# A change to a kernel

A Trainium2 kernel in Tile. Each change is traced through the code before it is run; then its result is given, and at the end why.

## The reference

~~~python
import numpy as np
def setup_inputs():
    batch, seq, dim = 16, 512, 1024
    num_loras = 8
    return {
        "x": np.random.randn(batch, seq, dim).astype(np.float32),
        "router_weights": np.random.randn(dim, num_loras).astype(np.float32),
    }
def reference(x: np.ndarray, router_weights: np.ndarray) -> np.ndarray:
    logits = np.matmul(x, router_weights)
    exp_logits = np.exp(logits - np.max(logits, axis=-1, keepdims=True))
    return (exp_logits / np.sum(exp_logits, axis=-1, keepdims=True)).astype(np.float32)
import numpy as _np_drawn
_drawn = setup_inputs
def setup_inputs():
    _np_drawn.random.seed(160462276)
    return _drawn()
~~~

## The kernel

This version passes the check below.

~~~python
from contextlib import ExitStack
import concourse.bass as bass
import concourse.tile as tile
from concourse import bass_utils, mybir
from concourse.masks import make_identity
from concourse._compat import with_exitstack
@with_exitstack
def kernel_body(
    ctx: ExitStack,
    tc: tile.TileContext,
    x: bass.AP,
    router_weights: bass.AP,
    out: bass.AP,
):
    nc = tc.nc
    P = 128
    B, S, D = x.shape
    D2, N = router_weights.shape
    assert D2 == D
    M = B * S
    KO = D // P
    J = M // P
    x_rows = x.rearrange("b s d -> (b s) d").rearrange("(p j) d -> p j d", p=P)
    out_rows = out.rearrange("b s n -> (b s) n").rearrange("(p j) n -> p j n", p=P)
    fp32 = mybir.dt.float32
    bf16 = mybir.dt.bfloat16
    Exp = mybir.ActivationFunctionType.Exp
    X = mybir.AxisListType.X
    ALU = mybir.AluOpType
    LOADS = [1, 1, 2] + [4] * 14 + [2, 1, 1]
    GROUPS = [8] * 7 + [4, 2, 1, 1]
    assert sum(LOADS) == J and sum(GROUPS) == J
    STORES = {6: (0, 56), len(GROUPS) - 1: (56, J)}
    const = ctx.enter_context(tc.tile_pool(name="const", bufs=1))
    xpool = ctx.enter_context(tc.tile_pool(name="x", bufs=1))
    xtp = ctx.enter_context(tc.tile_pool(name="xT", bufs=4))
    sm = ctx.enter_context(tc.tile_pool(name="sm", bufs=2))
    psum_t = ctx.enter_context(tc.tile_pool(name="psum_t", bufs=4, space=bass.MemoryType.PSUM))
    psum_l = ctx.enter_context(tc.tile_pool(name="psum_l", bufs=3, space=bass.MemoryType.PSUM))
    x_of = []
    with tc.manual_schedule():
        identity = const.tile([P, P], bf16)
        w_f32 = const.tile([P, KO, N], fp32)
        w_bf = const.tile([P, KO, N], bf16)
        outv = const.tile([P, J, N], fp32)
        nc.sync.dma_start(
            out=w_f32[:],
            in_=router_weights.rearrange("(ko ki) n -> ki ko n", ki=P),
        )
        j0 = 0
        for i, r in enumerate(LOADS):
            xb = xpool.tile([P, r, D], bf16, name=f"x_{i}", tag=f"x_{i}")
            nc.gpsimd.dma_start(out=xb[:], in_=x_rows[:, j0:j0 + r, :])
            x_of += [(xb, k) for k in range(r)]
            j0 += r
            if i == 0:
                make_identity(nc, identity)
        nc.vector.tensor_copy(out=w_bf[:], in_=w_f32[:])
        group_of = [(g, k) for g, n in enumerate(GROUPS) for k in range(n)]
        first = [sum(GROUPS[:g]) for g in range(len(GROUPS))]
        logits = {}
        pend = None
        def project(j, xT):
            g, k = group_of[j]
            if k == 0:
                logits[g] = psum_l.tile([P, GROUPS[g], N], fp32, name="lg")
            for ko in range(KO):
                nc.tensor.matmul(
                    logits[g][:, k, :],
                    lhsT=xT[:, ko, :],
                    rhs=w_bf[:, ko, :],
                    start=(ko == 0),
                    stop=(ko == KO - 1),
                )
            if k == GROUPS[g] - 1:
                softmax(g)
        def softmax(g):
            n, a = GROUPS[g], first[g]
            lg = logits.pop(g)
            mx = sm.tile([P, n, 1], fp32, name="mx")
            nc.vector.reduce_max(mx[:, :, 0], lg[:], axis=X)
            ex = sm.tile([P, n, N], fp32, name="ex")
            nc.vector.tensor_tensor(
                out=ex[:], in0=lg[:], in1=mx[:].broadcast_to([P, n, N]), op=ALU.subtract
            )
            ev = sm.tile([P, n, N], fp32, name="ev")
            nc.scalar.activation(ev[:], ex[:], func=Exp)
            ssum = sm.tile([P, n, 1], fp32, name="ssum")
            nc.vector.reduce_sum(ssum[:, :, 0], ev[:], axis=X)
            inv = sm.tile([P, n, 1], fp32, name="inv")
            nc.vector.reciprocal(inv[:], ssum[:])
            nc.vector.tensor_tensor(
                out=outv[:, a:a + n, :], in0=ev[:], in1=inv[:].broadcast_to([P, n, N]), op=ALU.mult
            )
            if g in STORES:
                lo, hi = STORES[g]
                nc.sync.dma_start(out=out_rows[:, lo:hi, :], in_=outv[:, lo:hi, :])
        for j in range(J):
            xb, k = x_of[j]
            pt = psum_t.tile([P, KO, P], bf16, name="pt")
            for ko in range(KO):
                nc.tensor.transpose(pt[:, ko, :], xb[:, k, ko * P:(ko + 1) * P], identity[:])
            xT = xtp.tile([P, KO, P], bf16, name="xT")
            nc.vector.tensor_copy(out=xT[:], in_=pt[:])
            if pend is not None:
                project(*pend)
            pend = (j, xT)
        project(*pend)
_INS = ['x', 'router_weights']
_OUTS = [((16, 512, 8), 'float32')]
def kernel(**inputs):
    import numpy as _np
    import concourse.bacc as _bacc
    import concourse.tile as _tile
    from concourse import mybir as _mybir
    from concourse.bass_utils import run_bass_kernel_spmd as _run
    nc = _bacc.Bacc("TRN2", target_bir_lowering=False, num_devices=1)
    arrays, args = {}, []
    for name in _INS:
        a = _np.ascontiguousarray(inputs[name])
        if a.dtype.kind in "iu":
            a = a.astype(_np.int64)
        arrays[f"in_{name}_dram"] = a
        args.append(nc.dram_tensor(f"in_{name}_dram", a.shape, _mybir.dt.from_np(a.dtype), kind="ExternalInput").ap())
    for i, (shape, dtype) in enumerate(_OUTS):
        dt = _mybir.dt.from_np(_np.dtype(dtype))
        args.append(nc.dram_tensor(f"out_{i}_dram", shape, dt, kind="ExternalOutput").ap())
    with _tile.TileContext(nc) as tc:
        kernel_body(tc, *args)
    r = _run(nc, [arrays], core_ids=[0])
    got = tuple(r.results[0][f"out_{i}_dram"] for i in range(len(_OUTS)))
    return got[0]
~~~

## The check

Each version is built for the chip and then run in the instruction-level simulator with its race detector on. The run must end, and the outputs must be finite and agree with the reference within bounds. A version can fail by a data race, a semaphore race, a deadlock, NaN or inf, wrong values, a read of memory that it has not written, or a refusal by the build. The simulator fills memory that was never written with NaN and refuses most reads of bytes that still belong to an earlier tile. Tile gives a tile its slot at its first write; tiles of one tag take their slots in the order in which the code first writes them, while other ready work may be reordered; a deadlock over slots is found when the kernel is built.

## Change 1, to the kernel above

~~~diff
--- before.py
+++ after.py
@@ -1,8 +1,8 @@
+import copy
 from contextlib import ExitStack
 import concourse.bass as bass
 import concourse.tile as tile
 from concourse import bass_utils, mybir
-from concourse.masks import make_identity
 from concourse._compat import with_exitstack
 @with_exitstack
 def kernel_body(
@@ -27,85 +27,339 @@
     Exp = mybir.ActivationFunctionType.Exp
     X = mybir.AxisListType.X
     ALU = mybir.AluOpType
-    LOADS = [1, 1, 2] + [4] * 14 + [2, 1, 1]
-    GROUPS = [8] * 7 + [4, 2, 1, 1]
-    assert sum(LOADS) == J and sum(GROUPS) == J
-    STORES = {6: (0, 56), len(GROUPS) - 1: (56, J)}
-    const = ctx.enter_context(tc.tile_pool(name="const", bufs=1))
-    xpool = ctx.enter_context(tc.tile_pool(name="x", bufs=1))
-    xtp = ctx.enter_context(tc.tile_pool(name="xT", bufs=4))
-    sm = ctx.enter_context(tc.tile_pool(name="sm", bufs=2))
-    psum_t = ctx.enter_context(tc.tile_pool(name="psum_t", bufs=4, space=bass.MemoryType.PSUM))
-    psum_l = ctx.enter_context(tc.tile_pool(name="psum_l", bufs=3, space=bass.MemoryType.PSUM))
-    x_of = []
-    with tc.manual_schedule():
-        identity = const.tile([P, P], bf16)
-        w_f32 = const.tile([P, KO, N], fp32)
-        w_bf = const.tile([P, KO, N], bf16)
-        outv = const.tile([P, J, N], fp32)
-        nc.sync.dma_start(
-            out=w_f32[:],
-            in_=router_weights.rearrange("(ko ki) n -> ki ko n", ki=P),
-        )
-        j0 = 0
+    LOADS = [4] * 13 + [2, 2, 2] + [1] * 5
+    PIECES = [4, 2, 2]
+    G = 8
+    TRIPS = 29
+    LOOP_T = 2 * TRIPS
+    ALONE = 3
+    DONE = 56
+    assert sum(LOADS) == J - 1 and sum(PIECES) == KO
+    VN, SN = 5, 3
+    place = [16640]
+    def sb(name, shape, dtype):
+        size = mybir.dt.size(dtype)
+        for n in shape[1:]:
+            size *= n
+        at = place[0]
+        place[0] = -(-(at + size) // 64) * 64
+        return nc.alloc_sbuf_tensor_at(name, shape, dtype, offset=at).ap()
+    def ps(name, shape, dtype):
+        return nc.alloc_psum_tensor(name, shape, dtype).ap()
+    with tc.tile_critical():
+        X_AT = place[0]
+        xa = sb("x_all", [P, J, D], bf16)
+        x_f32 = sb("x_f32", [P, LOADS[0], D], fp32)
+        identity = sb("identity", [P, P], bf16)
+        ident = sb("ident", [P, P], fp32)
+        w8 = sb("w8", [KO, P, N], fp32)
+        w_bf = sb("w_bf", [P, KO, N], bf16)
+        outv = sb("outv", [P, J, N], fp32)
+        filler = sb("filler", [P, 512], bf16)
+        xTv = [sb(f"xTv{i}", [P, VN, P], bf16) for i in range(2)]
+        xTs = [sb(f"xTs{i}", [P, SN, P], bf16) for i in range(2)]
+        xTz = [sb(f"xTz{i}", [P, n, P], bf16) for i, n in enumerate(PIECES)]
+        mx = [sb(f"mx{i}", [P, G, 1], fp32) for i in range(2)]
+        ex = [sb(f"ex{i}", [P, G, N], fp32) for i in range(2)]
+        ev = [sb(f"ev{i}", [P, G, N], fp32) for i in range(2)]
+        ssum = [sb(f"ssum{i}", [P, G, 1], fp32) for i in range(2)]
+        inv = [sb(f"inv{i}", [P, G, 1], fp32) for i in range(2)]
+        low = sb("low", [P, ALONE], fp32)
+        ev3 = sb("ev3", [P, ALONE, N], fp32)
+        sum3 = sb("sum3", [P, ALONE, 1], fp32)
+        inv3 = sb("inv3", [P, ALONE, 1], fp32)
+        LG_AT = 0x2000000
+        lg = ps("lg", [P, 2, G, 64], fp32)
+        ptv = [ps(f"ptv{i}", [P, 8, P], bf16) for i in range(2)]
+        pts = [ps(f"pts{i}", [P, 8, P], bf16) for i in range(2)]
+        spare = ps("spare", [P, 512], fp32)
+        extra = ps("extra", [P, 8, 64], fp32)
+        sem = tc.alloc_semaphore
+        s_f = [sem(f"s_f{i}") for i in range(2)]
+        s_w = sem("s_w")
+        s_ld = [sem(f"s_ld{i}") for i in range(len(LOADS))]
+        s_z = [sem(f"s_z{i}") for i in range(len(PIECES))]
+        s_cast = sem("s_cast")
+        s_m = sem("s_m")
+        s_d = sem("s_d")
+        s_id = sem("s_id")
+        s_idb = sem("s_idb")
+        s_fill = sem("s_fill")
+        s_wt = sem("s_wt")
+        s_wb = sem("s_wb")
+        s_xr = sem("s_xr")
+        s_tv = sem("s_tv")
+        s_ts = sem("s_ts")
+        s_cv = [sem(f"s_cv{i}") for i in range(2)]
+        s_cs = [sem(f"s_cs{i}") for i in range(2)]
+        s_zt = [sem(f"s_zt{i}") for i in range(len(PIECES))]
+        s_zc = [sem(f"s_zc{i}") for i in range(len(PIECES))]
+        s_p = sem("s_p")
+        s_ex = sem("s_ex")
+        s_ev = sem("s_ev")
+        s_low = sem("s_low")
+        s_e3 = sem("s_e3")
+        s_out = sem("s_out")
+        s_st = [sem(f"s_st{i}") for i in range(2)]
+        first = [sum(LOADS[:i]) for i in range(len(LOADS))]
+        load_of = [i for i, r in enumerate(LOADS) for _ in range(r)]
+        cols = [sum(PIECES[:i]) for i in range(len(PIECES))]
+        sp = nc.sync
+        for i in range(2):
+            sp.dma_start(
+                out=x_f32[:, 2 * i:2 * i + 2, :], in_=x_rows[:, 2 * i:2 * i + 2, :]
+            ).then_inc(s_f[i], 16)
+        for k in range(LOADS[0]):
+            sp.wait_ge(s_cast, k + 1).then_inc(s_xr, 1)
+        for i in range(1, len(LOADS)):
+            n = min(LOADS[i], LOOP_T + 1 - first[i])
+            if n > 0:
+                sp.wait_ge(s_ld[i], 16).then_inc(s_xr, n)
+        sp.wait_ge(s_z[0], 16)
+        sp.wait_ge(s_out, DONE // G)
+        sp.dma_start(out=out_rows[:, 0:DONE, :], in_=outv[:, 0:DONE, :]).then_inc(s_st[0], 16)
+        sp.wait_ge(s_out, DONE // G + 2)
+        sp.dma_start(out=out_rows[:, DONE:J, :], in_=outv[:, DONE:J, :]).then_inc(s_st[1], 16)
+        for s in s_st:
+            sp.wait_ge(s, 16)
         for i, r in enumerate(LOADS):
-            xb = xpool.tile([P, r, D], bf16, name=f"x_{i}", tag=f"x_{i}")
-            nc.gpsimd.dma_start(out=xb[:], in_=x_rows[:, j0:j0 + r, :])
-            x_of += [(xb, k) for k in range(r)]
-            j0 += r
-            if i == 0:
-                make_identity(nc, identity)
-        nc.vector.tensor_copy(out=w_bf[:], in_=w_f32[:])
-        group_of = [(g, k) for g, n in enumerate(GROUPS) for k in range(n)]
-        first = [sum(GROUPS[:g]) for g in range(len(GROUPS))]
-        logits = {}
-        pend = None
-        def project(j, xT):
-            g, k = group_of[j]
-            if k == 0:
-                logits[g] = psum_l.tile([P, GROUPS[g], N], fp32, name="lg")
-            for ko in range(KO):
-                nc.tensor.matmul(
-                    logits[g][:, k, :],
-                    lhsT=xT[:, ko, :],
-                    rhs=w_bf[:, ko, :],
-                    start=(ko == 0),
-                    stop=(ko == KO - 1),
+            if i:
+                nc.gpsimd.dma_start(
+                    out=xa[:, first[i]:first[i] + r, :], in_=x_rows[:, first[i]:first[i] + r, :]
+                ).then_inc(s_ld[i], 16)
+            if i == 2:
+                nc.gpsimd.memset(ident, 0.0).then_inc(s_m, 1)
+                nc.gpsimd.wait_ge(s_m, 1)
+                nc.gpsimd.affine_select(
+                    out=ident, in_=ident, compare_op=ALU.not_equal, fill=1.0, base=0,
+                    pattern=[[-1, P]], channel_multiplier=1,
+                ).then_inc(s_id, 1)
+                nc.gpsimd.memset(filler, 0.5).then_inc(s_fill, 1)
+        for i, n in enumerate(PIECES):
+            c = slice(cols[i] * P, (cols[i] + n) * P)
+            nc.gpsimd.dma_start(out=xa[:, J - 1, c], in_=x_rows[:, J - 1, c]).then_inc(s_z[i], 16)
+        pe = nc.tensor
+        r_x = [pe.alloc_register(f"rx{c}") for c in range(KO)]
+        r_l = pe.alloc_register("rl")
+        for c, r in enumerate(r_x):
+            pe.reg_mov(r, X_AT + D * 2 + c * P * 2 + (P - 1) * 2)
+        pe.reg_mov(r_l, LG_AT)
+        def at(ap, like, r):
+            return mybir.RegisterAccessPattern(
+                ap=ap, dtype=like.dtype, memsetref=like.tensor.name + "_set",
+                regref=r.name, is_regloc_offset=False, reg_ap_offset=r.name,
+                const_ap_offset=0, const_sub_tensor_id=0,
+            )
+        def again(like, **k):
+            return pe.add_instruction(copy.replace(like, name=f"I-{nc.next_id()}", **k))
+        def turn_ap(b, c):
+            return (ptv if c < VN else pts)[b][:, c if c < VN else c - VN, :]
+        def chunk(b, c):
+            return xTv[b][:, c, :] if c < VN else xTs[b][:, c - VN, :]
+        def loop_turn(b):
+            for c in range(KO):
+                if c == 0:
+                    pe.wait_ge(s_xr, 1).then_inc(s_xr, -1)
+                t = again(
+                    turn_like,
+                    ins=(turn_like.ins[0], at([[J * D, P], [1, P]], xa, r_x[c])),
+                    outs=(pe.lower_ap(turn_ap(b, c), opt=False),),
                 )
-            if k == GROUPS[g] - 1:
-                softmax(g)
-        def softmax(g):
-            n, a = GROUPS[g], first[g]
-            lg = logits.pop(g)
-            mx = sm.tile([P, n, 1], fp32, name="mx")
-            nc.vector.reduce_max(mx[:, :, 0], lg[:], axis=X)
-            ex = sm.tile([P, n, N], fp32, name="ex")
-            nc.vector.tensor_tensor(
-                out=ex[:], in0=lg[:], in1=mx[:].broadcast_to([P, n, N]), op=ALU.subtract
+                if c == VN - 1:
+                    t.then_inc(s_tv, 1)
+                if c == KO - 1:
+                    t.then_inc(s_ts, 1)
+            for c in range(KO):
+                pe.reg_add(r_x[c], r_x[c], D * 2)
+        def turn(j):
+            for c in range(KO):
+                t = pe.transpose(turn_ap(j % 2, c), xa[:, j, c * P:(c + 1) * P], identity)
+                if c == VN - 1:
+                    t.then_inc(s_tv, 1)
+                if c == KO - 1:
+                    t.then_inc(s_ts, 1)
+            return t
+        def multiply(b, dst):
+            for c in range(KO):
+                if c == 0:
+                    pe.wait_ge(s_cv[b], 1)
+                if c == VN:
+                    pe.wait_ge(s_cs[b], 1)
+                if dst is None:
+                    m = again(
+                        mult_like,
+                        ins=(
+                            pe.lower_ap(w_bf[:, c, :], opt=False),
+                            pe.lower_ap(chunk(b, c), opt=False, for_matmul_weights=True),
+                        ),
+                        outs=(at([[2 * G * 64, P], [1, N]], lg, r_l),),
+                        start_tensor_calc=(c == 0),
+                        stop_tensor_calc=(c == KO - 1),
+                    )
+                else:
+                    m = pe.matmul(
+                        dst, lhsT=chunk(b, c), rhs=w_bf[:, c, :],
+                        start=(c == 0), stop=(c == KO - 1),
+                    )
+                if c == 0:
+                    m.then_inc(s_cv[b], -1)
+                if c == VN:
+                    m.then_inc(s_cs[b], -1)
+                if c == KO - 1:
+                    m.then_inc(s_p, 1)
+            if dst is None:
+                pe.reg_add(r_l, r_l, 256)
+                pe.reg_alu(r_l, r_l, -4097, ALU.bitwise_and)
+        def fill():
+            return pe.matmul(spare, lhsT=filler[:, 0:P], rhs=filler, start=True, stop=True)
+        w_ps = extra[:, 0:N, 0:KO]
+        pe.wait_ge(s_id, 1)
+        pe.wait_ge(s_w, 16)
+        for n in range(N):
+            t = pe.transpose(w_ps[:, n, :], w8[:, :, n], ident[0:KO, 0:KO])
+        t.then_inc(s_wt, 1)
+        pe.wait_ge(s_fill, 1)
+        mult_like = fill().ins
+        pe.wait_ge(s_idb, 1)
+        pe.wait_ge(s_xr, 1).then_inc(s_xr, -1)
+        turn_like = pe.transpose(turn_ap(0, 0), xa[:, 0, 0:P], identity).ins
+        turn(0)
+        pe.wait_ge(s_wb, 1)
+        with pe.Fori(0, TRIPS):
+            loop_turn(1)
+            multiply(0, None)
+            fill()
+            loop_turn(0)
+            multiply(1, None)
+            fill()
+        def dst_of(j):
+            if j < J - ALONE:
+                return lg[:, (j // G) % 2, j % G, 0:N]
+            return (lg[:, 0, 0, 0:N], extra[:, 0, 0:N], lg[:, 1, G - 1, 0:N])[j - J + ALONE]
+        for j in range(LOOP_T, J - 2):
+            pe.wait_ge(s_ld[load_of[j + 1]], 16)
+            turn(j + 1)
+            multiply(j % 2, dst_of(j))
+        z_bank = [pts[1][:, 0:PIECES[0], :], ptv[1][:, 0:PIECES[1], :], ptv[0][:, 0:PIECES[2], :]]
+        Z_ORDER = (0, 1, 2)
+        def turn_piece(i):
+            pe.wait_ge(s_z[i], 16)
+            for c in range(PIECES[i]):
+                k = (cols[i] + c) * P
+                t = pe.transpose(z_bank[i][:, c, :], xa[:, J - 1, k:k + P], identity)
+            t.then_inc(s_zt[i], 1)
+        turn_piece(0)
+        turn_piece(1)
+        multiply((J - 2) % 2, dst_of(J - 2))
+        turn_piece(2)
+        todo = [(i, c) for i in Z_ORDER for c in range(PIECES[i])]
+        for k, (i, c) in enumerate(todo):
+            if c == 0:
+                pe.wait_ge(s_zc[i], 1)
+            m = pe.matmul(
+                dst_of(J - 1), lhsT=xTz[i][:, c, :], rhs=w_bf[:, cols[i] + c, :],
+                start=(k == 0), stop=(k == KO - 1),
             )
-            ev = sm.tile([P, n, N], fp32, name="ev")
-            nc.scalar.activation(ev[:], ex[:], func=Exp)
-            ssum = sm.tile([P, n, 1], fp32, name="ssum")
-            nc.vector.reduce_sum(ssum[:, :, 0], ev[:], axis=X)
-            inv = sm.tile([P, n, 1], fp32, name="inv")
-            nc.vector.reciprocal(inv[:], ssum[:])
-            nc.vector.tensor_tensor(
-                out=outv[:, a:a + n, :], in0=ev[:], in1=inv[:].broadcast_to([P, n, N]), op=ALU.mult
-            )
-            if g in STORES:
-                lo, hi = STORES[g]
-                nc.sync.dma_start(out=out_rows[:, lo:hi, :], in_=outv[:, lo:hi, :])
-        for j in range(J):
-            xb, k = x_of[j]
-            pt = psum_t.tile([P, KO, P], bf16, name="pt")
-            for ko in range(KO):
-                nc.tensor.transpose(pt[:, ko, :], xb[:, k, ko * P:(ko + 1) * P], identity[:])
-            xT = xtp.tile([P, KO, P], bf16, name="xT")
-            nc.vector.tensor_copy(out=xT[:], in_=pt[:])
-            if pend is not None:
-                project(*pend)
-            pend = (j, xT)
-        project(*pend)
+        m.then_inc(s_p, 1)
+        act = nc.scalar
+        act.dma_start(
+            out=w8, in_=router_weights.rearrange("(ko ki) n -> ko ki n", ko=KO)
+        ).then_inc(s_w, 16)
+        for k in range(LOADS[0]):
+            if k % 2 == 0:
+                act.wait_ge(s_f[k // 2], 16)
+            act.copy(xa[:, k, :], x_f32[:, k, :]).then_inc(s_cast, 1)
+        def power(g, n):
+            act.wait_ge(s_ex, g + 1)
+            act.activation(ev[g % 2][:, 0:n, :], ex[g % 2][:, 0:n, :], func=Exp).then_inc(s_ev, 1)
+        def power_alone(k):
+            act.wait_ge(s_low, k + 1)
+            act.activation(
+                ev3[:, k, :], dst_of(J - ALONE + k), func=Exp, bias=low[:, k:k + 1]
+            ).then_inc(s_e3, 1)
+        def act_copy(j):
+            act.wait_ge(s_ts, j + 1)
+            act.copy(xTs[j % 2], pts[j % 2][:, 0:SN, :]).then_inc(s_cs[j % 2], 1)
+        for j in range(J - 2):
+            act_copy(j)
+            if j >= G and j % G == 1:
+                power(j // G - 1, G)
+        power(DONE // G, J - ALONE - DONE)
+        power_alone(0)
+        act_copy(J - 2)
+        act.wait_ge(s_zt[0], 1)
+        act.copy(xTz[0], z_bank[0]).then_inc(s_zc[0], 1)
+        power_alone(1)
+        power_alone(2)
+        dve = nc.vector
+        dve.wait_ge(s_id, 1)
+        dve.tensor_copy(out=identity, in_=ident).then_inc(s_idb, 1)
+        dve.wait_ge(s_wt, 1)
+        dve.tensor_copy(out=w_bf, in_=w_ps.rearrange("p n ko -> p ko n")).then_inc(s_wb, 1)
+        def dve_copy(j):
+            dve.wait_ge(s_tv, j + 1)
+            dve.tensor_copy(out=xTv[j % 2], in_=ptv[j % 2][:, 0:VN, :]).then_inc(s_cv[j % 2], 1)
+        def group(g, n):
+            b = g % 2
+            rows = lg[:, b, 0:n, 0:N]
+            def peak():
+                dve.wait_ge(s_p, g * G + n)
+                dve.reduce_max(mx[b][:, 0:n, 0], rows, axis=X).then_inc(s_d, 1)
+            def diff():
+                dve.wait_ge(s_d, 3 * g + 1)
+                dve.tensor_tensor(
+                    out=ex[b][:, 0:n, :], in0=rows, in1=mx[b][:, 0:n, :].broadcast_to([P, n, N]),
+                    op=ALU.subtract,
+                ).then_inc(s_ex, 1)
+            def total():
+                dve.wait_ge(s_ev, g + 1)
+                dve.reduce_sum(ssum[b][:, 0:n, 0], ev[b][:, 0:n, :], axis=X).then_inc(s_d, 1)
+            def recip():
+                dve.wait_ge(s_d, 3 * g + 2)
+                dve.reciprocal(inv[b][:, 0:n, :], ssum[b][:, 0:n, :]).then_inc(s_d, 1)
+            def scale():
+                dve.wait_ge(s_d, 3 * g + 3)
+                dve.tensor_tensor(
+                    out=outv[:, g * G:g * G + n, :], in0=ev[b][:, 0:n, :],
+                    in1=inv[b][:, 0:n, :].broadcast_to([P, n, N]), op=ALU.mult,
+                ).then_inc(s_out, 1)
+            return [peak, diff, total, recip, scale]
+        def low_alone(k):
+            dve.wait_ge(s_p, J - ALONE + k + 1)
+            dve.reduce_max(
+                low[:, k:k + 1], dst_of(J - ALONE + k), axis=X, negate=True
+            ).then_inc(s_low, 1)
+        def dve_piece(i):
+            dve.wait_ge(s_zt[i], 1)
+            dve.tensor_copy(out=xTz[i], in_=z_bank[i]).then_inc(s_zc[i], 1)
+        later = []
+        for j in range(J - 2):
+            dve_copy(j)
+            if j >= G and j % G == 0:
+                later += group(j // G - 1, G)
+            if later:
+                later.pop(0)()
+        assert not later
+        later = group(DONE // G, J - ALONE - DONE)
+        later.pop(0)()
+        later.pop(0)()
+        low_alone(0)
+        dve_copy(J - 2)
+        later.pop(0)()
+        dve_piece(1)
+        dve_piece(2)
+        low_alone(1)
+        low_alone(2)
+        for f in later:
+            f()
+        dve.wait_ge(s_e3, ALONE)
+        dve.reduce_sum(sum3[:, :, 0], ev3, axis=X).then_inc(s_d, 1)
+        dve.wait_ge(s_d, 3 * (DONE // G + 1) + 1)
+        dve.reciprocal(inv3, sum3).then_inc(s_d, 1)
+        dve.wait_ge(s_d, 3 * (DONE // G + 1) + 2)
+        dve.tensor_tensor(
+            out=outv[:, J - ALONE:J, :], in0=ev3, in1=inv3.broadcast_to([P, ALONE, N]), op=ALU.mult
+        ).then_inc(s_out, 1)
 _INS = ['x', 'router_weights']
 _OUTS = [((16, 512, 8), 'float32')]
 def kernel(**inputs):
~~~

### Trace

1. The diff, hunk by hunk.
- Hunk 1: adds `import copy`, drops `make_identity`.
- Hunk 2: replaces all pools and the manual schedule by one `tile_critical` block. It has hand-placed SBUF tensors from offset 16640, PSUM tensors `lg`, `ptv`, `pts`, `spare`, `extra`, hand semaphores, five engine streams, and a TensorE loop of 29 trips with register addresses `r_x[c]` and `r_l`.

2. Constants and space. J = 64 and KO = 8. `LOADS` sums to 52 + 6 + 5 = 63 = J − 1. `first` = 0, 4, …, 48, 52, 54, 56, 58, 59, …, 62. SBUF per partition: `xa` 131072, `x_f32` 16384, `w8` 4096, `outv` 2048, the rest under 11 KiB. The end lies near 181 KB, well inside 224 KiB. PSUM: `lg` is 2·8·64·4 = 4096 bytes, two banks. `ptv` takes two banks, `pts` two, `spare` one, `extra` one. That is exactly eight.

3. Setup. GpSimd: `memset(ident)`, wait `s_m`, `affine_select`, `s_id`. VectorE copies `ident` to `identity` after `s_id` and raises `s_idb`. The weight transposes read `w8[:, :, n]` (8 partitions, 128 elements at step 8) after `s_w` = 16 and write `extra[:, n, 0:8]` in fp32. VectorE reads them after `s_wt`, and TensorE waits on `s_wb` before the loop. The cast of `x_f32` is made on ScalarE, and the casting DMAs run on GpSimd. All of these are legal and ordered.

4. Row readiness. SyncE gives `s_xr` 4 counts for the casts, 48 for loads 1 to 12, then 2 + 2 + 2. Load 16 gives min(1, 59 − 58) = 1, and load 17 gives 0. The total is 59. TensorE takes one count for row 0 and 58 in the loop (rows 1 to 58), so the counts match. One engine raises `s_xr` and one lowers it, in stream order. Rows 59 to 62 wait on `s_ld[load_of[j + 1]]`.

5. The register address `r_x[c]`. It starts at `X_AT + D * 2 + c * P * 2 + (P - 1) * 2`. `D * 2` selects row 1, and `c * P * 2` selects the chunk. Does the extra 254 bytes shift the read by 127 elements? `ins[1]` is the weights operand, as `multiply` shows with `for_matmul_weights=True` in that position. The Trainium skill, "TensorE: Matmul & The Clock Gate", describes weight columns as loaded in reverse for one mode and gives a negative step between chunks for fast loading. A start at the last column, byte 254, fits that exactly. The lowering of a register operand is not printed, so no fault is established here. After 58 additions of 2048 the last row read is 58, inside `xa`.

6. The register `r_l`. It starts at 0x2000000 and gains 256 per row, one `[64]` fp32 slot. Rows 0 to 7 land in bank 0 and rows 8 to 15 in bank 1. At row 16 the offset reaches 4096, and the mask −4097 clears bit 12, returning to slot 0. This equals `lg[:, (j // G) % 2, j % G]`, provided `lg`, allocated first, sits at the PSUM base. Each row's `start` clears only written-bits, and earlier rows are complete by then.

7. Transpose banks. TensorE order: turn 0, turn 1, multiply 0, turn 2, multiply 1, and so on. Can turn(j+2) overwrite `ptv[b]` or `pts[b]` while row j is being copied? Multiply j precedes it and waits on `s_cv[b]` and `s_cs[b]`, which the copies of row j raise. That closes it. Can `dve_copy(j + 2)` overwrite `xTv[b]` while multiply j reads it? It waits for `s_tv` ≥ j + 3, raised by turn(j+2), issued after multiply j. The Trainium skill, "PSUM — Partial Sum Buffer", states that matmuls start and complete in program order. `turn_like` writes `ptv[0]` chunk 0 once more before `turn(0)`, on the same engine, with the same data.

8. Reuse of `lg` banks. Group g is read by `peak` at VectorE step j = 8g + 8 and by `diff` at step 8g + 9. TensorE meanwhile writes rows 8g + 8 onward into the other bank. Row 8g + 16 rewrites the bank after `s_cv` from `dve_copy(8g + 16)`, later on VectorE than `diff`. Those semaphores fire on completion of a later instruction in a FIFO queue, with several instructions between.

9. Softmax buffers and counts. `s_d` gains three per group, and the waits 3g + 1, 3g + 2, 3g + 3 follow `peak`, `total`, `recip`. `diff(g+2)` rewrites `ex[b]` after `total(g)` waited on `s_ev` ≥ g + 1. `power(g+2)` rewrites `ev[b]` after `s_ex` ≥ g + 3, behind `scale(g)`. Deadlock test at g = 0: `power(0)` follows `act_copy(9)` and needs `diff` at step 9. That needs `peak`, hence `s_p` ≥ 8, hence copies up to row 7, all earlier. `total` at step 10 then passes. Group 6 runs at steps 56 to 60, so `later` is empty at 62.

10. Tail, PSUM destinations. Group 7 is rows 56 to 60, slots 0 to 4 of bank 1, with `peak` waiting on `s_p` ≥ 61. Row 61 goes to bank 0, last read by `diff(6)` at step 57, before `dve_copy(61)`. Row 62 goes to `extra`, read long before. Row 63 goes to bank 1, slot 7. Can it collide with `peak(7)` or `diff(7)` in that bank? Multiply 62 precedes it and waits on `s_cv[0]` from `dve_copy(62)`, which VectorE issues after both reads. `power_alone(k)` reads after `s_low` ≥ k + 1, so ScalarE never meets VectorE in one bank.

11. Tail, pieces. `z_bank[0]` = `pts[1]` and `z_bank[1]` = `ptv[1]` last held row 61, and multiply 61 waited for both copies. `z_bank[2]` = `ptv[0]` is written after multiply 62, which waited for `dve_copy(62)`. ScalarE reads `pts[0]` and then `pts[1]` after `s_zt[0]`. Waits: `act_copy(62)` follows `power_alone(0)`, which needs `s_p` ≥ 62 from multiply 61, independent of it. `dve_piece(2)` needs `s_zt[2]` after multiply 62, which needs only the copies of row 62. No cycle forms.

12. Stores. `s_out` = 7 covers rows 0 to 55. Group 7 gives 8 and the last three rows give 9 = `DONE // G + 2`. The final `s_d` waits are 25 and 26, after 24 from eight groups. `negate=True` makes the bias −max. Both stores are awaited. Loads 1 to 20 and the three pieces are each awaited by some engine.

13. Weighing. No count, bank or wait disagrees, and no cycle appears. The riskiest new accesses are the register-addressed reads with the 254-byte start and the write of row 63 into bank 1 of `lg`. The first fits a reversed weight load but rests on unprinted lowering. The second is closed by `pe.wait_ge(s_cv[b], 1)` in multiply 62. The remaining risks are a race report on the decremented semaphores or a build refusal of the hand-made operands, and neither follows from a printed line. The forecast is a pass.

Verdict before the run: it passes the check (chance of passing: 66 in 100).

### Result

The version failed with a semaphore race.

~~~text
SemaphoreRace: PE (I-199) waits for semaphore $138 s_cv0 >= 1 but is not ordered after PE (I-200) (decremented it to 0), which can make it false again: on hardware the wait may pass before that, after it, or never.
~~~

## Trying a fix

The message sets the wait on `s_cv0` (I-199) against the decrement to 0 (I-200). In `multiply` these are likely `pe.wait_ge(s_cv[b], 1)` and the matmul with `m.then_inc(s_cv[b], -1)`, met again one trip later. The matmul lowers the count only on completion, which the sequencer does not await. The next trip's wait may therefore still see row j's 1 and pass before `dve_copy(j + 2)`. The wait on `s_cv[1]` between them does not help: its copy follows turn(j+1), issued before multiply j. The added `m.then_inc(s_cv[b], -1)` set it off. A repair that keeps the decrement must lower the count before the sequencer reaches the next wait; putting it on the wait, as `s_xr` does, supplies this. `s_cs[b]` has the same slip.

~~~diff
--- before.py
+++ after.py
@@ -183,7 +183,7 @@
             for c in range(KO):
                 if c == 0:
-                    pe.wait_ge(s_cv[b], 1)
+                    pe.wait_ge(s_cv[b], 1).then_inc(s_cv[b], -1)
                 if c == VN:
-                    pe.wait_ge(s_cs[b], 1)
+                    pe.wait_ge(s_cs[b], 1).then_inc(s_cs[b], -1)
                 if dst is None:
                     m = again(
@@ -202,8 +202,4 @@
                         start=(c == 0), stop=(c == KO - 1),
                     )
-                if c == 0:
-                    m.then_inc(s_cv[b], -1)
-                if c == VN:
-                    m.then_inc(s_cs[b], -1)
                 if c == KO - 1:
                     m.then_inc(s_p, 1)
~~~

Each wait now consumes its own count in TensorE's instruction stream, so the next wait on that semaphore follows the decrement. The next increment comes from a copy of row j + 2, behind turn(j+2), which is issued after the wait of row j; it cannot meet the decrement. Counts stay at one up and one down per row. Reuse of `xTv[b]` and `xTs[b]` still rests on `s_tv` and `s_ts`. The remaining risk is a later fault, such as the register-held addresses, hidden by this early stop. Chance of passing: 88 in 100.

The patched version passed the check.

The pass confirms that lowering the count on the wait removes the reported race; it does not test the two semaphores apart, and the patched version was not run on a chip. The patch cures the fault, adds no wait and gives up no part of the change. By the code, the mended `s_cv` wait alone would already order `s_cs`, through turn(j+2). No other printed place needs mending. "Likely" concerns only the unprinted instruction numbers: outside `multiply`, no printed line waits on `s_cv` or lowers it.

## Why change 1 failed

The rule comes from the message: a wait must be ordered after any earlier decrement that can make it false again. A decrement ordered after the wait, such as that of the same row, does no harm. The Trainium skill, "PSUM — Partial Sum Buffer", agrees: an update on an engine instruction fires at completion. Before the change, Tile placed these waits itself.

Harm on a chip is unsettled: 33 matmuls and transposes lie between decrement and wait, against a 64-deep queue; weight loads are not counted.

The trace in hindsight. Step 7 went wrong. It said multiply j "waits on `s_cv[b]` and `s_cs[b]`, which the copies of row j raise. That closes it." It assumed that each wait is met by its own row's increment and never quoted `m.then_inc(s_cv[b], -1)`. The threshold is 1 for every row, so a count left from an earlier row meets it too. The contrast was printed: `s_xr` is lowered on the wait itself. Step 7 cited program-order completion, which orders matmuls among themselves and not a separate wait behind them.

Steps 8, 10 and 11 leaned on the same waits, and so did step 13 where it calls the bank 1 write "closed by `pe.wait_ge(s_cv[b], 1)` in multiply 62". In the patched version that argument holds. Step 13's "No count, bank or wait disagrees" is false for the waits on `s_cv` and `s_cs`. Its "neither follows from a printed line" is false for the semaphore race. Step 5's citation on reversed weights concerns DoubleRow, which this kernel does not set, so it supported little, though the pass shows that the 254-byte start was no fault in the check.

To carry over. When hand-written code reuses a semaphore with a fixed threshold and a decrement, find which instruction carries the decrement. If it fires on completion of an engine instruction, look for a chain that orders the next wait on that semaphore after that completion.
